# Transformer block with four mixing branches, cross-attention and convolutional feed-forward

A Trainium2 kernel in Tile, and a series of changes to it. Each change is traced through the code, then its result is given.

The kernel streams weight units through the sync queue into three `raw` slots, and `prep_one` splits each half unit into a high and a low float32r part on the scalar and vector engines. `chunk_tm` and `chunk_fm` pull halves in a fixed order with `next_half` and accumulate three products per block in PSUM, in the `mm` or `sd` pool. After a half they call `step()`, which resumes each generator in `active` once, so attention, recurrence, normalisation and gating code is interleaved with the projections in program order. Activations live in 32 `g` slots and 8 `h` slots. Semaphores are generated from the traced reads and writes, and a tile's slot is given back after its last traced access.

## The inputs

The reference program's inputs, by name, type and shape:

~~~text
x: float32 [1, 256, 2048]
mem: float32 [1, 256, 2048]
w_in: float32 [1, 2048, 13080]
nsa_cmp_pos: float32 [1, 2, 32, 64]
nsa_cmp_w: float32 [1, 2, 32, 64, 64]
hgrn_lb_logits: float32 [1, 512]
hgrn_norm_g: float32 [1, 512]
pool_w: float32 [1, 4, 128, 128]
pool_scale: float32 [1, 512]
sg_ln_g: float32 [1, 512]
sg_ln_b: float32 [1, 512]
sg_w: float32 [1, 4, 128, 128]
sg_b: float32 [1, 4, 128]
w_branch: float32 [1, 4, 512, 2048]
w_mix_out: float32 [1, 2048, 2048]
ln_mix_g: float32 [1, 2048]
ln_mix_b: float32 [1, 2048]
mem_ln_g: float32 [2048]
mem_ln_b: float32 [2048]
xattn_q: float32 [1, 2048, 512]
xattn_k: float32 [1, 2048, 512]
xattn_v: float32 [1, 2048, 512]
xattn_o: float32 [1, 512, 2048]
ln_x_g: float32 [1, 2048]
ln_x_b: float32 [1, 2048]
ffn_in: float32 [1, 2048, 11264]
ffn_conv_w: float32 [1, 3, 5632]
ffn_conv_b: float32 [1, 5632]
ffn_out: float32 [1, 5632, 2048]
ln_ffn_g: float32 [1, 2048]
ln_ffn_b: float32 [1, 2048]
~~~

## The kernel

This version passes the check below. Parts that the changes do not touch are left out, as marked.

~~~python
from contextlib import ExitStack
import numpy as np
import concourse.bass as bass
import concourse.tile as tile
from concourse import mybir
from concourse._compat import with_exitstack
F32 = mybir.dt.float32
F32R = mybir.dt.float32r
AF = mybir.ActivationFunctionType
ALU = mybir.AluOpType
AX = mybir.AxisListType
P = 128
T = 256
D = 2048
FF = 5632
EPS = 1e-5
ALPHA = 2.0 ** 0.25
NEG = -1e32
C_ID = 0
C_D0 = 128
C_D1 = 256
C_DC = 512
C_RM = 544
C_EPS = 545
C_MEMG = 546
C_MEMB = 562
C_MIXG = 578
C_MIXB = 594
C_LXG = 610
C_LXB = 626
C_PSC = 642
C_CW = 646
C_CB = 778
C_POS = 822
C_SEL = 886
C_END = 1014
LEVELS = (64, 32, 16, 8, 4, 2, 1)
CH_F, CH_Q, CH_I, CH_G = "hf", "hq", "hi", "hg"
@with_exitstack
def trunk_kernel(ctx: ExitStack, tc: tile.TileContext, A, out: bass.AP):
    nc = tc.nc
    ctx.enter_context(tc.manual_schedule())
    p_raw = ctx.enter_context(tc.tile_pool(name="raw", bufs=3))
    p_wh = ctx.enter_context(tc.tile_pool(name="wh", bufs=4))
    p_wl = ctx.enter_context(tc.tile_pool(name="wl", bufs=4))
    p_g = ctx.enter_context(tc.tile_pool(name="g", bufs=32))
    p_h = ctx.enter_context(tc.tile_pool(name="h", bufs=8))
    p_c = ctx.enter_context(tc.tile_pool(name="c", bufs=1))
    p_s = ctx.enter_context(tc.tile_pool(name="s", bufs=8))
    p_mm = ctx.enter_context(tc.tile_pool(name="mm", bufs=4, space=bass.MemoryType.PSUM))
    p_sd = ctx.enter_context(tc.tile_pool(name="sd", bufs=4, space=bass.MemoryType.PSUM))
    uid = [0]
    def nm(s):
        uid[0] += 1
        return f"{s}_{uid[0]}"
    def g_tile(shape, dt=F32, s="g"):
        return p_g.tile(shape, dt, tag="g", name=nm(s))
    def h_tile(shape, dt=F32, s="h"):
        return p_h.tile(shape, dt, tag="h", name=nm(s))
    def s_tile(n, s="s"):
        return p_s.tile([P, n], F32, tag=f"s{n}", name=nm(s))
    def mm_ps(s="mm"):
        return p_mm.tile([P, 512], F32, tag="mm", name=nm(s))
    def sd_ps(s="sd"):
        return p_sd.tile([P, 512], F32, tag="sd", name=nm(s))
    def rf(ap):
        return ap.bitcast(F32)
    V, S, G, PE = nc.vector, nc.scalar, nc.gpsimd, nc.tensor
    def split(h_out, l_out, src):
        S.copy(h_out, src)
        V.tensor_sub(l_out, src, rf(h_out))
# ... lines 72 to 76 left out
    XT = []
    def issue_x(k0, n):
        r = xraw[k0 // 4]
        nc.sync.dma_start(r[:, k0 % 4:k0 % 4 + n, :], A["xT"][:, k0:k0 + n, :])
    def issue_dma():
        u = st["dma"]
        if u >= len(units):
            return
        src, n = units[u]
        if u < 4:
            xraw.append(g_tile([P, 4, T], s="xtraw"))
        r = p_raw.tile([P, 4, n], F32, tag="raw", name=nm("raw"))
        rr = r.rearrange("p a n -> p (a n)")
        if u == 0:
            issue_x(0, 1)
            for q in range(4):
                nc.sync.dma_start(rr[:, q * n:(q + 1) * n], src[:, q * n:(q + 1) * n])
                if q < 3:
                    issue_x(q + 1, 1)
        else:
            if u < 4:
                issue_x(4 * u, 4)
            nc.sync.dma_start(rr, src)
        raws[u] = r
        st["dma"] += 1
    spill = set()
    def prep_one():
        i = st["prep"]
        u, hh = divmod(i, 2)
        if u >= len(units):
            return
        while st["dma"] <= u:
            issue_dma()
        n = units[u][1]
        r = raws[u]
        if i in spill:
            wh, wl = g_tile([P, 2, n], F32R, s="wh"), g_tile([P, 2, n], F32R, s="wl")
        else:
            wh = p_wh.tile([P, 2, n], F32R, tag="wh", name=nm("wh"))
            wl = p_wl.tile([P, 2, n], F32R, tag="wl", name=nm("wl"))
        if i < 8:
            x2 = g_tile([P, 2, 2, T], F32R, s="xT")
            XT.append(x2)
            step_ = 1 if i < 2 else 2
            for q in range(0, 2, step_):
                split(x2[:, q:q + step_, 0, :], x2[:, q:q + step_, 1, :], xraw[u][:, 2 * hh + q:2 * hh + q + step_, :])
                split(wh[:, q:q + step_, :], wl[:, q:q + step_, :], r[:, 2 * hh + q:2 * hh + q + step_, :])
        else:
            split(wh, wl, r[:, 2 * hh:2 * hh + 2, :])
        preps[i] = (wh, wl)
        st["prep"] += 1
        if hh == 1:
            del raws[u]
            issue_dma()
    cur = [0]
    def next_half(ahead=2):
        i = cur[0]
        cur[0] += 1
        prep_to(i + ahead)
        return preps.pop(i)
    def prep_to(i):
        while st["prep"] <= min(i, 2 * len(units) - 1):
            prep_one()
    active = []
    def step():
        for gen in list(active):
            try:
                next(gen)
            except StopIteration:
                active.remove(gen)
    def drain():
        while active:
            step()
    def tm_half(ps, X, hb, nk, w, t):
        wh, wl = w
        n = wh.shape[2]
        for j in range(2):
            first = hb == 0 and j == 0
            last = hb == nk // 2 - 1 and j == 1
            xh = X[hb][:, j, 0, t * P:(t + 1) * P]
            xl = X[hb][:, j, 1, t * P:(t + 1) * P]
            PE.matmul(ps[:, :n], xh, wh[:, j, :], start=first, stop=False)
            PE.matmul(ps[:, :n], xh, wl[:, j, :], start=False, stop=False)
            PE.matmul(ps[:, :n], xl, wh[:, j, :], start=False, stop=last)
    def skewed(parts, evac, ahead=0):
        base = cur[0]
        ws = []
        for t in range(2):
            for k, (ps, X, hb, nk, ev) in enumerate(parts):
# ... lines 166 to 172 left out
                step()
    def chunk_tm(X, nk, evac):
        ps = [mm_ps(), mm_ps()]
        for hb in range(nk // 2):
            w = next_half()
            for t in range(2):
                tm_half(ps[t], X, hb, nk, w, t)
            if hb == nk // 2 - 1:
                evac(ps)
            step()
    def chunk_fm(X, nk, evac, alloc=None):
        ps = [(alloc or mm_ps)() for _ in range(4)]
        for hb in range(nk // 2):
            wh, wl = next_half()
            for c in range(4):
                for j in range(2):
                    first = hb == 0 and j == 0
                    last = hb == nk // 2 - 1 and j == 1
                    x2 = X[hb][:, j, :, :].rearrange("p a t -> p (a t)")
                    if first:
                        PE.matmul(ps[c], wh[:, j, c * P:(c + 1) * P], x2, start=True, stop=False)
                    PE.matmul(ps[c][:, :T], wl[:, j, c * P:(c + 1) * P], X[hb][:, j, 0, :], start=False, stop=False)
                    if not first:
                        PE.matmul(ps[c], wh[:, j, c * P:(c + 1) * P], x2, start=False, stop=last)
            if hb == nk // 2 - 1:
                evac(ps)
            step()
    def fm_sum(dst, ps, scale=1.0, shape=None):
        tmp = h_tile([P, T], s="fmt")
        S.activation(tmp, ps[:, T:], AF.Copy, scale=scale)
        src, t2 = ps[:, :T], tmp[:, :]
        if shape is not None:
            src, t2 = shape(src), shape(t2)
        V.scalar_tensor_tensor(dst, src, scale, t2, op0=ALU.mult, op1=ALU.add)
    cst = p_c.tile([P, C_END], F32, tag="cst", name="cst")
    ident = cst[:, C_ID:C_ID + P]
    eps = cst[:, C_EPS:C_EPS + 1]
    def consts():
        yield
        yield
        G.dma_start(cst, A["cst"])
    def load(name, shape, s, pool=g_tile):
        t_ = pool(shape, s=s)
        G.dma_start(t_, A[name])
        return t_
    def load_row(name, n, s, pool=h_tile):
        t_ = pool([P, n], s=s)
        G.dma_start(t_, A[name].partition_broadcast(P))
        return t_
    BR = {}
    def br_alloc(n):
        BR[n] = [g_tile([P, 2, 2, T], F32R, s=f"br{n}") for _ in range(2)]
    done = set()
    hg = {}
    def hg_f(ps):
        fs = g_tile([P, 2, 512], s="hgf")
        for t in range(2):
            S.activation(fs[:, t, :], ps[t], AF.Sigmoid)
        hg["f"] = fs
    def hg_q(ps):
        hg["qk"] = [g_tile([P, 4, 2, P], s="qk") for _ in range(2)]
        for h in range(4):
            tmp = h_tile([P, T], s="fmt")
            S.copy(tmp, ps[h][:, T:])
            for t in range(2):
                V.tensor_add(hg["qk"][t][:, h, 1, :], ps[h][:, t * P:(t + 1) * P], tmp[:, t * P:(t + 1) * P])
        hg["q_ok"] = True
    def hg_i(ps):
        iv = g_tile([P, 2, 512], s="hgi")
        for t in range(2):
            S.copy(iv[:, t, :], ps[t])
        hg["i"] = iv
    def hg_g(ps):
        sg = g_tile([P, 2, 512], s="hgs")
        ng = load_row("norm_g", 512, "ng")
        for t in range(2):
            S.activation(sg[:, t, :], ps[t], AF.Silu)
            V.tensor_mul(sg[:, t, :], sg[:, t, :], ng)
        hg["sg"] = sg
    def hgrn():
        for _ in range(4):
            yield
        lg = load_row("lb_logits", 512, "lg")
        lbt = h_tile([P, 512], s="lb")
        oml = h_tile([P, 512], s="oml")
        hgm_raw = g_tile([P, 1024], s="hgmr")
        G.dma_start(hgm_raw, A["hgM"][:, 0:1024])
        hgm_raw2 = h_tile([P, 512], s="hgmr2")
        G.dma_start(hgm_raw2, A["hgM"][:, 640:1152])
        yield
        V.tensor_sub(lbt, lg, lg)
        S.activation(lbt, lbt, AF.Exp)
        yield
        V.reciprocal(oml, lbt)
        yield
        V.tensor_mul(lbt, lbt, oml)
        V.tensor_sub(lbt, lbt, lbt)
        V.tensor_scalar(oml, lbt, -1.0, 1.0, op0=ALU.mult, op1=ALU.add)
        hgm = g_tile([P, 1024], F32R, s="hgm")
        G.tensor_copy(hgm, hgm_raw)
        hgm2 = h_tile([P, 512], F32R, s="hgm2")
        G.tensor_copy(hgm2, hgm_raw2)
        hmask = load("hgmask", [P, 8, P], "hmask")
        yield
        while "f" not in hg:
            yield
        fs = hg["f"]
# ... lines 280 to 304 left out
        def stage_a(h, t):
            x = g_tile([P, 8, P], s="X")
            for q in range(2):
                pe = sd_ps()
                for k, w in enumerate((lh, ll)):
                    c0 = t * P + q * 512
                    lhsT = w[:, t, h * P:(h + 1) * P]
                    rhs = hgm[:, c0:c0 + 512] if c0 + 512 <= 1024 else hgm2
                    PE.matmul(pe, lhsT, rhs, start=k == 0, stop=k == 1)
                S.activation(x[:, 4 * q:4 * q + 4, :], pe.rearrange("p (l t) -> p l t", l=4), AF.Exp)
            b = qk[t][:, h, :, :]
            ci, l0 = (0, 1) if t == 0 else (7, 0)
            V.tensor_mul(x[:, ci, :], x[:, ci, :], b[:, t, :])
            for n, m in enumerate(LEVELS):
                v = bass.AP(tensor=b.tensor, offset=b.offset, ap=[list(b.ap[0]), [2 * m, P // (2 * m)], [P + m, 2], [1, m]])
                xv = x[:, l0 + n, :].rearrange("p (b two m) -> p b two m", two=2, m=m)
                V.tensor_tensor(xv, xv, v, op=ALU.mult)
            xs[h, t] = (x, ci, l0)
        def stage_b(h, t):
            x, ci, l0 = xs[h, t]
            pm = g_tile([P, 8, P], s="Pm")
            for q in range(2):
                pp = sd_ps()
                for r in range(4):
                    n = 4 * q + r
                    o = pp[:, r * P:(r + 1) * P]
                    if n < 7:
                        PE.matmul(o, x[:, l0 + n, :], x[:, l0 + n, :], start=True, stop=True)
                    else:
                        PE.matmul(o, qk[t][:, h, 0, :], qk[t][:, h, 1, :], start=True, stop=True)
                V.tensor_mul(pm[:, 4 * q:4 * q + 4, :], pp.rearrange("p (l t) -> p l t", l=4), hmask[:, 4 * q:4 * q + 4, :])
            a = h_tile([P, 3, P], s="At") if t == 0 else at[h]
            at[h] = a
            V.tensor_reduce(out=a[:, t, :], in_=pm.rearrange("p l t -> p t l"), axis=AX.X, op=ALU.add)
            if t == 1:
                x0, c0, _ = xs[h, 0]
                pc = sd_ps()
                PE.matmul(pc[:, :P], x0[:, c0, :], x[:, ci, :], start=True, stop=True)
                S.copy(a[:, 2, :], pc[:, :P])
                del xs[h, 0], xs[h, 1]
        ot = [None, None]
        while "i" not in hg or "sg" not in hg:
            yield
        iv, sg = hg["i"], hg["sg"]
        on = g_tile([P, 2, 512], s="hgo")
        hss = s_tile(8, "hss")
        def stage_c(h):
            a = at[h]
            po = sd_ps()
            hs = slice(h * P, (h + 1) * P)
            PE.matmul(po[:, :P], a[:, 0, :], iv[:, 0, hs], start=True, stop=True)
            PE.matmul(po[:, P:2 * P], a[:, 2, :], iv[:, 0, hs], start=True, stop=False)
            PE.matmul(po[:, P:2 * P], a[:, 1, :], iv[:, 1, hs], start=False, stop=True)
            S.copy(on[:, :, hs], po[:, :2 * P].rearrange("p (t c) -> p t c", t=2))
            sq = h_tile([P, 2, P], s="sq")
            for t in range(2):
                S.activation(sq[:, t, :], on[:, t, hs], AF.Square, accum_out=hss[:, 2 * h + t:2 * h + t + 1])
        its = [(h, t) for h in range(4) for t in range(2)]
        for n, (h, t) in enumerate(its):
            stage_a(h, t)
            yield
            stage_b(h, t)
            if t == 1:
                yield
                stage_c(h)
        yield
        br_alloc(1)
        hr = s_tile(8, "hr")
        V.tensor_scalar(hr, hss, 1.0 / P, EPS, op0=ALU.mult, op1=ALU.add)
        S.activation(hr, hr, AF.Sqrt)
        V.reciprocal(hr, hr)
        for t in range(2):
            for h in range(4):
                hs = slice(h * P, (h + 1) * P)
                V.scalar_tensor_tensor(on[:, t, hs], on[:, t, hs], hr[:, 2 * h + t:2 * h + t + 1], sg[:, t, hs], op0=ALU.mult, op1=ALU.mult)
        yield
        for t in range(2):
            pt = sd_ps()
            for h in range(4):
                PE.transpose(pt[:, h * P:(h + 1) * P], on[:, t, h * P:(h + 1) * P], ident)
            for q in range(2):
                o = BR[1][q]
                split(o[:, :, 0, t * P:(t + 1) * P], o[:, :, 1, t * P:(t + 1) * P],
                      pt[:, q * 256:(q + 1) * 256].rearrange("p (j t) -> p j t", j=2))
            yield
        done.add(1)
    ns = {}
    def ns_kv(ps):
# ... lines 393 to 404 left out
    def ns_q(ps):
        qt = g_tile([P, 4, T], s="nq")
        for j in range(4):
            fm_sum(qt[:, j, :], ps[j], scale=0.125)
        ns["q"] = qt
    def ns_v(ps):
        vp = ns["vp"]
        gs = s_tile(48, "gs")
        for t in range(2):
            pv = ps[t][:, :T].rearrange("p (b g e) -> p b g e", b=2, g=2)
            for g in range(2):
                S.copy(vp[:, t, :, g, 64 * g:64 * g + 64], pv[:, :, g, :])
            S.activation(gs[:, 24 * t:24 * t + 24], ps[t][:, T:T + 24], AF.Sigmoid)
        gv = gs[:, 0:24].rearrange("p (j n g) -> p j n g", j=4, n=3)[:, :, 0, :]
        V.tensor_scalar(gv, gv, cst[:, C_RM:C_RM + 1], None, op0=ALU.mult)
        ns["gs"] = gs
    def nsa_pre():
        ns["kb"] = g_tile([P, 2, 2, T], s="kb")
        G.memset(ns["kb"], 0.0)
        yield
        ns["vp"] = g_tile([P, 2, 2, 2, P], s="vp")
        G.memset(ns["vp"], 0.0)
        ns["kcb"] = p_c.tile([P, 2, 16], F32, tag="kcb", name="kcb")
        G.memset(ns["kcb"], 0.0)
        yield
    def nsa():
# ... lines 431 to 512 left out
        def stage_s(j, t):
            n = P * (t + 1)
            dd = cst[:, C_D0:C_D0 + P] if t == 0 else cst[:, C_D1:C_D1 + T]
            sp = g_tile([P, 4, n], s="S")
            mx = s_tile(4, "mx")
            sm = s_tile(4, "sm4")
            lhsT = qt[:, j, t * P:(t + 1) * P]
            for b in range(2 - (t == 0)):
                ps = sd_ps()
                if t == 0:
                    PE.matmul(ps, lhsT, kbv[:, :, 0:P], start=True, stop=True)
                    for g in range(2):
                        V.scalar_tensor_tensor(sp[:, g::2, :], dd.unsqueeze(1).to_broadcast([P, 2, P]), 2.0 ** -(4 * g + j + 1),
                                               ps.rearrange("p (b g s) -> p b g s", b=2, g=2)[:, :, g, :], op0=ALU.mult, op1=ALU.add)
                else:
                    PE.matmul(ps, lhsT, kb[:, b, :, :].rearrange("p g s -> p (g s)"), start=True, stop=True)
                    for g in range(2):
                        V.scalar_tensor_tensor(sp[:, 2 * b + g, :], dd, 2.0 ** -(4 * g + j + 1), ps[:, g * T:(g + 1) * T], op0=ALU.mult, op1=ALU.add)
            V.tensor_reduce(out=mx, in_=sp, axis=AX.X, op=ALU.max, negate=True)
            for n_ in range(4):
                S.activation(sp[:, n_, :], sp[:, n_, :], AF.Exp, bias=mx[:, n_:n_ + 1], accum_out=sm[:, n_:n_ + 1])
            V.reciprocal(sm, sm)
            c0 = 24 * t + 6 * j + 2
            V.tensor_mul(sm, sm, gs[:, c0:c0 + 4])
            for n_ in range(4):
                V.tensor_scalar(sp[:, n_, :], sp[:, n_, :], sm[:, n_:n_ + 1], None, op0=ALU.mult)
            pr[j, t] = sp
        pts = {}
        def stage_t(j, t):
            sp = pr.pop((j, t))
            pt_s = g_tile([P, t + 1, 4, P], s="PT")
            for k in range(t + 1):
                pt = sd_ps()
                for n_ in range(4):
                    PE.transpose(pt[:, n_ * P:(n_ + 1) * P], sp[:, n_, k * P:(k + 1) * P], ident)
                if k == 0:
                    S.copy(pt_s[:, k, :, :], pt.rearrange("p (n t) -> p n t", n=4))
                else:
                    V.tensor_copy(pt_s[:, k, :, :], pt.rearrange("p (n t) -> p n t", n=4))
            pts[j, t] = pt_s
        def stage_o(j, t):
            pt_s = pts.pop((j, t))
            po = sd_ps()
            k_ = 0
            tot = 4 * (t + 1) + 1
            for k in range(t + 1):
                for n_ in range(4):
                    b, g = divmod(n_, 2)
                    PE.matmul(po[:, :P], vp[:, k, b, g, :], pt_s[:, k, n_, :], start=k_ == 0, stop=False)
                    k_ += 1
            PE.matmul(po[:, :P], vcb[:, j, :], pcts[t], start=False, stop=True)
            o = BR[0][j // 2]
            split(o[:, j % 2, 0, t * P:(t + 1) * P], o[:, j % 2, 1, t * P:(t + 1) * P], po[:, :P])
        its = [(j, t) for t in range(2) for j in range(4)]
        for n in range(len(its) + 2):
            if n >= 2:
                stage_o(*its[n - 2])
            if 1 <= n <= len(its):
                stage_t(*its[n - 1])
            yield
            if n < len(its):
                stage_s(*its[n])
            yield
        done.add(0)
    pl = {}
    def pl_c(ps):
        c = g_tile([P, 2, 512], s="plc")
        for t in range(2):
            S.copy(c[:, t, :], ps[t])
        pl["c"] = c
    def pool_mix():
        bands = []
        for i in range(2):
            b = g_tile([P, 2, 384], s="band")
            G.dma_start(b, A["band"][:, 2 * i:2 * i + 2, :])
            bands.append(b)
        pw = load("pool_w", [P, 4, P], "pw", pool=h_tile)
        while "c" not in pl or 0 not in done:
            yield
        c = pl["c"]
# ... lines 593 to 612 left out
    def sg_v(ps):
        v = g_tile([P, 2, 512], s="sgv")
        for t in range(2):
            S.activation(v[:, t, :], ps[t], AF.Gelu_apprx_tanh)
        sgs["v"] = v
    def sg_u(ps):
        u = g_tile([P, 4, T], s="sgu")
        for c in range(4):
            fm_sum(u[:, c, :], ps[c])
        S.activation(u, u, AF.Gelu_apprx_tanh)
        sgs["u"] = u
# ... lines 624 to 679 left out
    MT = []
    def to_fm(tm, dst):
        for t in range(2):
            pt = sd_ps()
            for k in range(4):
                PE.transpose(pt[:, k * P:(k + 1) * P], tm[:, t, k * P:(k + 1) * P], ident)
            for q in range(2):
                o = dst[q]
                split(o[:, :, 0, t * P:(t + 1) * P], o[:, :, 1, t * P:(t + 1) * P],
                      pt[:, q * 256:(q + 1) * 256].rearrange("p (j t) -> p j t", j=2))
            yield
    def merge(dc, m, k, n):
        sig = g_tile([P, 2, 512], s="sig")
        def ev_gate(ps):
            for t in range(2):
                S.activation(sig[:, t, :], ps[t], AF.Sigmoid)
        def ev_y(ps):
            for t in range(2):
                if k == 0:
                    V.tensor_mul(m[:, t, :], ps[t], sig[:, t, :])
                else:
                    V.tensor_mul(sig[:, t, :], ps[t], sig[:, t, :])
                    V.tensor_add(m[:, t, :], m[:, t, :], sig[:, t, :])
# ... lines 703 to 706 left out
    for dc in range(4):
# ... lines 708 to 711 left out
        MT += dst
        active.append(to_fm(m, dst))
    drain()
    def ln_stats(stt, t):
        mv = s_tile(2, "mv")
        V.bn_aggr(mv, stt[:, t, :, :].rearrange("p a b -> p (a b)"))
        rs = s_tile(1, "rs")
        S.activation(rs, mv[:, 1:2], AF.Sqrt, bias=eps)
        V.reciprocal(rs, rs)
        nmr = s_tile(1, "nmr")
        V.tensor_scalar(nmr, mv[:, 0:1], rs, -1.0, op0=ALU.mult, op1=ALU.mult)
        return rs, nmr, mv
    def fm_ln(z, stt, cg, cb, dst):
        for t in range(2):
            rs, nmr, _ = ln_stats(stt, t)
            S.activation(z[0][:, t, :], z[0][:, t, :], AF.Identity, bias=nmr, scale=rs)
            yield
            for n in range(4):
                if n < 3:
                    S.activation(z[n + 1][:, t, :], z[n + 1][:, t, :], AF.Identity, bias=nmr, scale=rs)
                pt = sd_ps()
                for k in range(4):
                    PE.transpose(pt[:, k * P:(k + 1) * P], z[n][:, t, k * P:(k + 1) * P], ident)
                full = h_tile([P, 4, P], s="lnf")
                for k in range(4):
                    c = 4 * n + k
                    V.tensor_scalar(full[:, k, :], pt[:, k * P:(k + 1) * P], cst[:, cg + c:cg + c + 1], cst[:, cb + c:cb + c + 1],
                                    op0=ALU.mult, op1=ALU.add)
                yield
                for q in range(2):
                    o = dst[2 * n + q]
                    split(o[:, :, 0, t * P:(t + 1) * P], o[:, :, 1, t * P:(t + 1) * P], full[:, 2 * q:2 * q + 2, :])
                yield
    def tm_ln(z, stt, t, gain, dst, wait):
        gg, bb = gain
        rs, nmr, _ = ln_stats(stt, t)
        def norm(n):
            h, r = divmod(n, 2)
            zz = z[n][:, t, :]
            S.activation(zz, zz, AF.Identity, bias=nmr, scale=rs)
            V.tensor_mul(zz, zz, gg[h][:, 512 * r:512 * r + 512])
            G.tensor_add(zz, zz, bb[h][:, 512 * r:512 * r + 512])
        norm(0)
        for _ in range(wait):
            yield
        for n in range(4):
            if n < 3:
                norm(n + 1)
            pt = sd_ps()
            for k in range(4):
                PE.transpose(pt[:, k * P:(k + 1) * P], z[n][:, t, k * P:(k + 1) * P], ident)
            for q in range(2):
                o = dst[2 * n + q]
                split(o[:, :, 0, t * P:(t + 1) * P], o[:, :, 1, t * P:(t + 1) * P],
                      pt[:, q * 256:(q + 1) * 256].rearrange("p (j t) -> p j t", j=2))
            yield
    def load_gain(i):
        res = []
        for k in range(2):
            row = []
            for h in range(2):
                t_ = g_tile([P, 1024], s="gain")
                G.dma_start(t_, A["lnv"][2 * i + k, 1024 * h:1024 * h + 1024].partition_broadcast(P))
                row.append(t_)
            res.append(row)
        return res
    def new_x(k, s):
        return [g_tile([P, 2, 2, T], F32R, s=s) for _ in range(k)]
    MEMT = []
    def mem_gen():
        mt = []
        stt = s_tile(48, "stt")
        stv = stt.rearrange("p (t n s) -> p t n s", t=2, n=4)
        for n in range(4):
            t_ = g_tile([P, 2, 512], s="mem")
            G.dma_start(t_, A["memr"][n])
            mt.append(t_)
        yield
        yield
        for n in range(4):
            for t in range(2):
                V.bn_stats(stv[:, t, n, :], mt[n][:, t, :])
            yield
        MEMT.extend(new_x(8, "memT"))
        yield from fm_ln(mt, stv, C_MEMG, C_MEMB, MEMT)
    def residual(z, stv, done_t):
        def ev(ps, n, t):
            V.scalar_tensor_tensor(z[n][:, t, :], z[n][:, t, :], ALPHA, ps, op0=ALU.mult, op1=ALU.add)
            V.bn_stats(stv[:, t, n, :], z[n][:, t, :])
            if n == 3:
                done_t(t)
        return ev
    def residual_chunks(X, nk, z, stv, done_t, ahead=0):
        ev = residual(z, stv, done_t)
        nh = nk // 2
        todo = [(n, hb) for n in range(4) for hb in range(nh)]
        banks = {}
        for n, hb in todo[:-4]:
            if hb == 0:
                banks[n] = [mm_ps(), mm_ps()]
            w = next_half()
            for t in range(2):
                tm_half(banks[n][t], X, hb, nk, w, t)
            if hb == nh - 1:
                for t in range(2):
                    ev(banks[n][t], n, t)
            step()
        for n, hb in todo[-4:]:
            if n not in banks:
                banks[n] = [mm_ps(), mm_ps()]
        skewed([(banks[n], X, hb, nk, n if hb == nh - 1 else None) for n, hb in todo[-4:]], ev, ahead)
    def new_stats():
        stt = s_tile(48, "stt")
        return stt.rearrange("p (t n s) -> p t n s", t=2, n=4)
    z = []
    for n in range(4):
        t_ = g_tile([P, 2, 512], s="xr")
        G.dma_start(t_, A["xr"][n])
        z.append(t_)
    active.append(mem_gen())
    gain1 = load_gain(0)
    stv = new_stats()
    X1 = []
    def ln1(t):
        if t == 0:
            X1.extend(new_x(8, "x1T"))
        active.append(tm_ln(z, stv, t, gain1, X1, (5, 5)[t]))
    residual_chunks(MT, 16, z, stv, ln1)
    kt = g_tile([P, 4, T], s="kT")
    qx = g_tile([P, 4, T], s="qxT")
    def ev_to(dst):
        def ev(ps):
            for h in range(4):
                fm_sum(dst[:, h, :], ps[h])
        return ev
    chunk_fm(MEMT, 16, ev_to(kt))
    drain()
    chunk_fm(X1, 16, ev_to(qx))
    va = {}
    OX = new_x(2, "oxT")
    xscale = 128.0 ** -0.5
    def xattn():
        pps = []
        for t in range(2):
            pr = g_tile([P, 4, T], s="xP")
            mx = s_tile(4, "mx")
            sm = s_tile(4, "sm4")
            for q in range(2):
                sp = sd_ps()
                for r in range(2):
                    h = 2 * q + r
                    PE.matmul(sp[:, r * T:(r + 1) * T], qx[:, h, t * P:(t + 1) * P], kt[:, h, :], start=True, stop=True)
                V.tensor_reduce(out=mx[:, 2 * q:2 * q + 2], in_=sp.rearrange("p (r m) -> p r m", r=2), axis=AX.X, op=ALU.max)
                V.tensor_scalar(mx[:, 2 * q:2 * q + 2], mx[:, 2 * q:2 * q + 2], -xscale, None, op0=ALU.mult)
                for r in range(2):
                    h = 2 * q + r
                    S.activation(pr[:, h, :], sp[:, r * T:(r + 1) * T], AF.Exp, bias=mx[:, h:h + 1], scale=xscale, accum_out=sm[:, h:h + 1])
            V.reciprocal(sm, sm)
            for h in range(4):
                V.tensor_scalar(pr[:, h, :], pr[:, h, :], sm[:, h:h + 1], None, op0=ALU.mult)
            pps.append(pr)
            yield
        pvs = []
        for t in range(2):
            pr = pps[t]
            pt_s = g_tile([P, 2, 4, P], s="xPT")
            for k in range(2):
                pt = sd_ps()
                for h in range(4):
                    PE.transpose(pt[:, h * P:(h + 1) * P], pr[:, h, k * P:(k + 1) * P], ident)
                S.copy(pt_s[:, k, :, :], pt.rearrange("p (h t) -> p h t", h=4))
            pvs.append(pt_s)
            yield
        while "v" not in va:
            yield
        vx = va["v"]
        for t in range(2):
            po = sd_ps()
            for h in range(4):
                for k in range(2):
                    PE.matmul(po[:, h * P:(h + 1) * P], vx[:, k, h * P:(h + 1) * P], pvs[t][:, k, h, :], start=k == 0, stop=k == 1)
            for q in range(2):
                o = OX[q]
                split(o[:, :, 0, t * P:(t + 1) * P], o[:, :, 1, t * P:(t + 1) * P],
                      po[:, q * 256:(q + 1) * 256].rearrange("p (j t) -> p j t", j=2))
            yield
    def ev_v(ps):
        vx = g_tile([P, 2, 512], s="vx")
        for t in range(2):
            S.copy(vx[:, t, :], ps[t])
        va["v"] = vx
    active.append(xattn())
    chunk_tm(MEMT, 16, ev_v)
    gain2 = load_gain(1)
    stv2 = new_stats()
    drain()
    X2 = []
    def ln2(t):
        if t == 0:
            X2.extend(new_x(8, "x2T"))
        active.append(tm_ln(z, stv2, t, gain2, X2, (4, 4)[t]))
    first = cur[0] + 4
    spill.update(range(first, first + 4))
    residual_chunks(OX, 4, z, stv2, ln2, ahead=4)
    UT = {}
    def ffn_gate(ps, c, gall):
        for k in range(4):
            f = 4 * c + k
            gt = h_tile([P, T + 2], s="gt")
            G.memset(gt[:, 0:2], 0.0)
            fm_sum(gt[:, 2:], ps[k])
            yield
            ac = h_tile([P, T], s="ac")
            cw = C_CW + 3 * f
            V.tensor_scalar(ac, gt[:, 0:T], cst[:, cw:cw + 1], cst[:, C_CB + f:C_CB + f + 1], op0=ALU.mult, op1=ALU.add)
            V.scalar_tensor_tensor(ac, gt[:, 1:T + 1], cst[:, cw + 1:cw + 2], ac, op0=ALU.mult, op1=ALU.add)
            V.scalar_tensor_tensor(ac, gt[:, 2:T + 2], cst[:, cw + 2:cw + 3], ac, op0=ALU.mult, op1=ALU.add)
            S.activation(gall[:, k, :], ac, AF.Silu)
            yield
    def ffn_up(ps, c, gall):
        for k in range(4):
            f = 4 * c + k
            u = h_tile([P, T], s="uf")
            fm_sum(u, ps[k])
            yield
            V.tensor_mul(u, u, gall[:, k, :])
            o = ut(f)
            split(o[:, f % 2, 0, :], o[:, f % 2, 1, :], u)
            yield
    def ut(f):
        if f // 2 not in UT:
            UT[f // 2] = g_tile([P, 2, 2, T], F32R, s="uT")
        return UT[f // 2]
    def ffn(c):
        gall = g_tile([P, 4, T], s="gall")
        chunk_fm(X2, 16, lambda ps: active.append(ffn_gate(ps, c, gall)))
        chunk_fm(X2, 16, lambda ps: active.append(ffn_up(ps, c, gall)), alloc=sd_ps)
    def up_first(up, gall):
        ps = [mm_ps(), mm_ps()]
        skewed([(ps, X2, hb, 16, None) for hb in range(4)], None)
        for hb in range(4, 8):
            w = next_half()
            for t in range(2):
                tm_half(ps[t], X2, hb, 16, w, t)
                if hb == 7:
                    S.copy(up[:, t, :], ps[t])
            step()
        def rest():
            yield
            for k in range(4):
                pt = mm_ps()
                for t in range(2):
                    PE.transpose(pt[:, t * P:(t + 1) * P], up[:, t, k * P:(k + 1) * P], ident)
                S.copy(upT[:, k, :], pt[:, :T])
                yield
            while not fin:
                yield
            for k in range(4):
                V.tensor_mul(upT[:, k, :], upT[:, k, :], gall[:, k, :])
                o = ut(k)
                split(o[:, k % 2, 0, :], o[:, k % 2, 1, :], upT[:, k, :])
                yield
        fin = []
        upT = g_tile([P, 4, T], s="upT")
        active.append(rest())
        def gate0(ps):
            def go():
                yield from ffn_gate(ps, 0, gall)
                fin.append(1)
            active.append(go())
        chunk_fm(X2, 16, gate0, alloc=sd_ps)
    up_first(g_tile([P, 2, 512], s="up0"), g_tile([P, 4, T], s="gall"))
    for n in range(4):
        nc.sync.dma_start(A["x2"][n], z[n])
    for c in range(1, 11):
        ffn(c)
    drain()
    z = []
    for n in range(4):
        t_ = g_tile([P, 2, 512], s="xr2")
        G.dma_start(t_, A["x2"][n])
        z.append(t_)
    gain3 = load_gain(2)
    stv3 = new_stats()
    def ln3(t):
        def go():
            rs, nmr, mv = ln_stats(stv3, t)
            for n in range(4):
                h, r = divmod(n, 2)
                zz = z[n][:, t, :]
                gg, bb = (gain3[k][h][:, 512 * r:512 * r + 512] for k in range(2))
                if n % 2:
                    S.activation(zz, zz, AF.Identity, bias=nmr, scale=rs)
                    G.tensor_mul(zz, zz, gg)
                    G.tensor_add(zz, zz, bb)
                else:
                    V.scalar_tensor_tensor(zz, zz, mv[:, 0:1], gg, op0=ALU.subtract, op1=ALU.mult)
                    V.scalar_tensor_tensor(zz, zz, rs, bb, op0=ALU.mult, op1=ALU.add)
                (S if n % 2 else nc.sync).dma_start(out[t * P:(t + 1) * P, n * 512:(n + 1) * 512], zz)
                if t == 0:
                    yield
        active.append(go())
    residual_chunks(UT, 44, z, stv3, ln3)
    drain()
def _shape_constants():
    p = np.arange(P)
    s = np.arange(T)
    c = np.zeros((P, C_MEMG), np.float32)
    c[:, C_ID:C_ID + P] = np.eye(P)
    d0 = p[:, None] - s[None, :P]
    c[:, C_D0:C_D0 + P] = np.where(d0 >= 0, -d0, NEG)
    d1 = P + p[:, None] - s[None, :]
    c[:, C_D1:C_D1 + T] = np.where(d1 >= 0, -d1, NEG)
    for t in range(2):
        dc = P * t + p[:, None] - (16 * np.arange(15)[None, :] + 31)
        c[:, C_DC + 16 * t:C_DC + 16 * t + 15] = np.where(dc >= 0, -dc, NEG)
        c[:, C_DC + 16 * t + 15] = NEG
    c[:, C_RM] = p >= 31
    c[:, C_EPS] = EPS
    hm = np.zeros((P, 9, P), np.float32)
    u, t = p[:, None], p[None, :]
    hm[:, 0] = u > t
    hm[:, 8] = u <= t
# ... lines 1035 to 1055 left out
    return c, hm.reshape(P, 1152), mask, band, vm
def _units(w, cols):
    k = w.shape[0]
    return np.ascontiguousarray(w[:, cols].reshape(k // 512, 4, P, -1).transpose(0, 2, 1, 3))
def _layout(i):
    L = {}
# ... lines 1062 to 1065 left out
    b0, c0, d0, m0 = 1304, 3352, 3864, 4888
    def blk(o):
        return np.arange(o, o + 512)
    seq = []
    for cols in (blk(b0 + 512), blk(b0), blk(b0 + 1024), blk(b0 + 1536), np.concatenate([kv[0], kv[1], kv[2], kv[4]])):
        seq.append(_units(w_in, cols))
    L["wv"] = _units(w_in, np.concatenate([kv[3], kv[5], gcols])).reshape(4, P, -1)
    for cols in (qcols, blk(d0 + 512), blk(d0), blk(c0)):
        seq.append(_units(w_in, cols))
    wb = i["w_branch"][0]
    arows = np.arange(512).reshape(2, 4, 64).transpose(1, 0, 2).reshape(-1)
    for dc in range(4):
        for n in (1, 0, 2, 3):
            seq.append(_units(w_in, blk(m0 + n * D + dc * 512)))
            w = wb[n][arows] if n == 0 else wb[n]
            seq.append(_units(w, blk(dc * 512)))
    for n in range(4):
        seq.append(_units(i["w_mix_out"][0], blk(n * 512)))
    seq.append(_units(i["xattn_k"][0], blk(0)))
    seq.append(_units(i["xattn_q"][0], blk(0)))
    seq.append(_units(i["xattn_v"][0], blk(0)))
    for n in range(4):
        seq.append(_units(i["xattn_o"][0], blk(n * 512)))
    fi = i["ffn_in"][0]
    for c in range(11):
        pair = [_units(fi, blk(c * 512)), _units(fi, blk(FF + c * 512))]
        seq += pair if c else pair[::-1]
    for n in range(4):
        seq.append(_units(i["ffn_out"][0], blk(n * 512)))
    L["wa"] = np.concatenate(seq, 0).reshape(-1, P, 2048)
    L["xT"] = np.ascontiguousarray(i["x"][0].T.reshape(16, P, T).transpose(1, 0, 2))
    L["xr"] = np.ascontiguousarray(i["x"][0].reshape(2, P, 4, 512).transpose(2, 1, 0, 3))
    L["memr"] = np.ascontiguousarray(i["mem"][0].reshape(2, P, 4, 512).transpose(2, 1, 0, 3))
    cst, hm, mask, band, vm = _shape_constants()
    sel = np.zeros((P, P), np.float32)
    sel[:16] = np.tile(np.eye(16, dtype=np.float32), 8)
    def pv(a):
        return a.reshape(-1, P).T
    cw = i["ffn_conv_w"][0].reshape(3, 44, P).transpose(2, 1, 0).reshape(P, 132)
    pos = i["nsa_cmp_pos"][0]
    pos = np.concatenate([pos, pos], 2).transpose(2, 0, 1).reshape(P, 64)
    L["cst"] = np.ascontiguousarray(np.concatenate([
        cst, pv(i["mem_ln_g"]), pv(i["mem_ln_b"]), pv(i["ln_mix_g"][0]), pv(i["ln_mix_b"][0]), pv(i["ln_x_g"][0]), pv(i["ln_x_b"][0]),
        pv(i["pool_scale"][0]), cw, pv(i["ffn_conv_b"][0]), pos, sel], 1))
# ... lines 1110 to 1124 left out
def _unit_list(A):
    u = [(A["wa"][k], 512) for k in range(A["wa"].shape[0])]
    return u[:20] + [(A["wv"][k], 280) for k in range(4)] + u[20:]
def kernel(**inputs):
# ... lines 1129 to 1134 left out
    for name, a in lay.items():
        arrays[f"in_{name}"] = a
        A[name] = nc.dram_tensor(f"in_{name}", a.shape, mybir.dt.from_np(a.dtype), kind="ExternalInput").ap()
    A["units"] = _unit_list(A)
    A["x2"] = nc.dram_tensor("x2_scratch", (4, P, 2, 512), F32, kind="Internal").ap()
    out = nc.dram_tensor("out_0", (T, D), F32, kind="ExternalOutput").ap()
# ... lines 1141 to 1145 left out
~~~

## The check

Each version is built for the chip and then run in the instruction-level simulator with its race detector on. The run must end, and the outputs must be finite and agree with the reference within bounds. A version can fail by a data race (a PSUM bank conflict among them), a semaphore race, a deadlock, NaN or inf, wrong values, a read of memory that it has not written, or a refusal by the build. The simulator fills memory that was never written with NaN and refuses most reads of bytes that still belong to an earlier tile. Tile gives a tile its slot at its first write; tiles of one tag take their slots in the order in which the code first writes them, while other ready work may be reordered; a deadlock over slots is found when the kernel is built.

## Change 1, to the kernel above

~~~diff
--- before.py
+++ after.py
@@ -208,9 +208,9 @@
     ident = cst[:, C_ID:C_ID + P]
     eps = cst[:, C_EPS:C_EPS + 1]
     def consts():
-        yield
-        yield
-        G.dma_start(cst, A["cst"])
+        while st["dma"] < 4:
+            yield
+        nc.sync.dma_start(cst, A["cst"])
     def load(name, shape, s, pool=g_tile):
         t_ = pool(shape, s=s)
         G.dma_start(t_, A[name])
@@ -250,9 +250,10 @@
             V.tensor_mul(sg[:, t, :], sg[:, t, :], ng)
         hg["sg"] = sg
     def hgrn():
-        for _ in range(4):
-            yield
-        lg = load_row("lb_logits", 512, "lg")
+        while st["dma"] < 5:
+            yield
+        lg = h_tile([P, 512], s="lg")
+        nc.sync.dma_start(lg, A["lb_logits"].partition_broadcast(P))
         lbt = h_tile([P, 512], s="lb")
         oml = h_tile([P, 512], s="oml")
         hgm_raw = g_tile([P, 1024], s="hgmr")
~~~

The loads of `cst` and `lb_logits` move from the gpsimd queue to the sync queue, and each now waits for a count in `st["dma"]` instead of a fixed number of yields. Two things are to be checked: whether `cst` is written in program order before the first instruction that reads it, and whether the `h` slot `lg` takes is free without any weight load queued behind it on sync.

`next_half` calls `prep_to(i + 2)`, and `prep_one` ends with `issue_dma()` whenever `hh == 1`. The fourth call (i = 3) prepares half 5, the second of unit 2, so `st["dma"]` is then at least 4; the sixth (i = 5) prepares half 7 and makes it at least 5. The `step()` after i = 3 lets `consts` write `cst`, which has its own slot in `p_c`. The first block of `wa` has eight halves, so its evacuation comes at i = 7, and `hgrn` cannot pass `while "f" not in hg` before then. The printed readers of `ident`, `eps` and `C_RM` are traced after that evacuation, behind the write.

At i = 5 no evacuation has run, so `fm_sum`, `hg_q` and `hg_g` hold no `h` tile. `lg` takes a free slot of eight; `lbt`, `oml`, `hgm_raw2` and `hgm2` bring the count to at most five. The `lg` load waits for no release. Weight loads behind it wait only for `raw` slots, which splits traced earlier give back, so the queue moves on.

Verdict: it passes the check.

Result: the version passed the check.

## Change 2, on top of change 1

~~~diff
--- before.py
+++ after.py
@@ -257,9 +257,9 @@
         lbt = h_tile([P, 512], s="lb")
         oml = h_tile([P, 512], s="oml")
         hgm_raw = g_tile([P, 1024], s="hgmr")
-        G.dma_start(hgm_raw, A["hgM"][:, 0:1024])
+        nc.sync.dma_start(hgm_raw, A["hgM"][:, 0:1024])
         hgm_raw2 = h_tile([P, 512], s="hgmr2")
-        G.dma_start(hgm_raw2, A["hgM"][:, 640:1152])
+        nc.sync.dma_start(hgm_raw2, A["hgM"][:, 640:1152])
         yield
         V.tensor_sub(lbt, lg, lg)
         S.activation(lbt, lbt, AF.Exp)
@@ -565,11 +565,11 @@
             o = BR[0][j // 2]
             split(o[:, j % 2, 0, t * P:(t + 1) * P], o[:, j % 2, 1, t * P:(t + 1) * P], po[:, :P])
         its = [(j, t) for t in range(2) for j in range(4)]
-        for n in range(len(its) + 2):
-            if n >= 2:
-                stage_o(*its[n - 2])
-            if 1 <= n <= len(its):
-                stage_t(*its[n - 1])
+        for n in range(len(its) + 3):
+            if n >= 3:
+                stage_o(*its[n - 3])
+            if 2 <= n < len(its) + 2:
+                stage_t(*its[n - 2])
             yield
             if n < len(its):
                 stage_s(*its[n])
@@ -845,7 +845,20 @@
             for h in range(4):
                 fm_sum(dst[:, h, :], ps[h])
         return ev
+    def v_half(lo, hi):
+        for hb in range(lo, hi):
+            w = next_half()
+            for t in range(2):
+                tm_half(psv[t], MEMT, hb, 16, w, t)
+            if hb == 7:
+                vx = g_tile([P, 2, 512], s="vx")
+                for t in range(2):
+                    S.copy(vx[:, t, :], psv[t])
+                va["v"] = vx
+            step()
     chunk_fm(MEMT, 16, ev_to(kt))
+    psv = [sd_ps(), sd_ps()]
+    v_half(0, 4)
     drain()
     chunk_fm(X1, 16, ev_to(qx))
     va = {}
@@ -896,13 +909,8 @@
                 split(o[:, :, 0, t * P:(t + 1) * P], o[:, :, 1, t * P:(t + 1) * P],
                       po[:, q * 256:(q + 1) * 256].rearrange("p (j t) -> p j t", j=2))
             yield
-    def ev_v(ps):
-        vx = g_tile([P, 2, 512], s="vx")
-        for t in range(2):
-            S.copy(vx[:, t, :], ps[t])
-        va["v"] = vx
     active.append(xattn())
-    chunk_tm(MEMT, 16, ev_v)
+    v_half(4, 8)
     gain2 = load_gain(1)
     stv2 = new_stats()
     drain()
~~~

The `hgM` loads move to the sync queue, `stage_t` and `stage_o` trail `stage_s` by one more round, and the xattn V projection is split around the Q projection through `v_half`. Two things are to be checked: whether `_layout` places weight units in `wa` in the order `v_half` and `chunk_fm(X1, ...)` consume them, and whether the `sd` slots beside `psv` suffice until its copy.

`_layout` appends `xattn_k`, `xattn_q` and `xattn_v` in that order. Each has 2048 rows, so `_units` gives four units, which `prep_one` cuts into eight halves, and `next_half` hands halves out by `cur[0]` alone. `chunk_fm(MEMT, 16, ev_to(kt))` takes the K halves. `v_half(0, 4)` then takes Q halves 0 to 3 and multiplies them with `MEMT[0]` to `MEMT[3]` into `psv`. `chunk_fm(X1, 16, ev_to(qx))` takes Q halves 4 to 7 and V halves 0 to 3; `v_half(4, 8)` takes V halves 4 to 7. All are [P, 2, 512], so no shape check objects. `vx` mixes Q and V weights, and so does `qx`.

`psv` keeps two of the four `sd` slots until `S.copy(vx[:, t, :], psv[t])`. Meanwhile `xattn` takes `sp` and `pt` tiles whose readers are traced in the same resume, and `po` is taken only once `va["v"]` exists. Two slots serve them. The kernel therefore ends, and the false `qx` and `vx` pass through `xattn` into `out`.

Verdict: it gives wrong values.

Result: the version gave wrong values.

~~~text
output 0 (1, 256, 2048): relative error 1.285e+00 (under 2e-2 is asked for); farthest at (0, 196, 843): 3.2446682453155518 for -3.0445592403411865
~~~

## Change 3, to the kernel above

~~~diff
--- before.py
+++ after.py
@@ -256,9 +256,9 @@
         lbt = h_tile([P, 512], s="lb")
         oml = h_tile([P, 512], s="oml")
         hgm_raw = g_tile([P, 1024], s="hgmr")
-        G.dma_start(hgm_raw, A["hgM"][:, 0:1024])
+        nc.sync.dma_start(hgm_raw, A["hgM"][:, 0:1024])
         hgm_raw2 = h_tile([P, 512], s="hgmr2")
-        G.dma_start(hgm_raw2, A["hgM"][:, 640:1152])
+        nc.sync.dma_start(hgm_raw2, A["hgM"][:, 640:1152])
         yield
         V.tensor_sub(lbt, lg, lg)
         S.activation(lbt, lbt, AF.Exp)
@@ -364,9 +364,11 @@
             stage_a(h, t)
             yield
             stage_b(h, t)
-            if t == 1:
-                yield
-                stage_c(h)
+            if n >= 3 and t == 1:
+                stage_c(h - 1)
+        yield
+        yield
+        stage_c(3)
         yield
         br_alloc(1)
         hr = s_tile(8, "hr")
@@ -564,11 +566,11 @@
             o = BR[0][j // 2]
             split(o[:, j % 2, 0, t * P:(t + 1) * P], o[:, j % 2, 1, t * P:(t + 1) * P], po[:, :P])
         its = [(j, t) for t in range(2) for j in range(4)]
-        for n in range(len(its) + 2):
-            if n >= 2:
-                stage_o(*its[n - 2])
-            if 1 <= n <= len(its):
-                stage_t(*its[n - 1])
+        for n in range(len(its) + 3):
+            if n >= 3:
+                stage_o(*its[n - 3])
+            if 2 <= n < len(its) + 2:
+                stage_t(*its[n - 2])
             yield
             if n < len(its):
                 stage_s(*its[n])
~~~

The `hgM` loads move to the sync queue, `stage_c` runs one head later, and `stage_t` and `stage_o` trail `stage_s` by one more round. Two things are to be checked: whether the eight `h` slots hold each `at[h]` until its later `stage_c` without a wait cycle, and whether the 32 `g` slots hold the additional `S` tile kept in `pr`.

`stage_b(h, 0)` takes `at[h]`, `stage_b(h, 1)` reuses it, and `stage_c(h - 1)` follows in the same resume. `at[h + 1]` is first written after that, so two such tiles are live together, never three. With `hgm2` and `sq`, or later `kc`, `vc` and `sq` or one `fm_sum` tile, that makes at most five of eight `h` slots. The matmuls of `stage_c` need an `sd` slot, `iv` and `a`, and no new `h` tile, so they release `at[h - 1]` without waiting for a later one.

In round n, `stage_t(*its[n - 2])` stands before `stage_s(*its[n])`, so `pr` holds two `S` tiles instead of one, and `pts` holds one `PT`. `ns_q` writes `qt` at half 55, while `hgrn` needs 14 yields after its four blocks end at half 31, so its stage tiles are gone. Beside the three stand eight `XT` tiles, `kb`, `vp`, `qt`, four in `BR[0]` and `BR[1]`, two `band` tiles and `c`, `v`, `u`: 23 of 32 in the printed lines. `stage_t` releases an `S` with one `sd` slot and its `PT`, so nothing circles.

Verdict: it passes the check.

Result: the version passed the check.

## Change 4, on top of change 3

This one passes the check and is taken as given; a later change starts from it.

~~~diff
--- before.py
+++ after.py
@@ -99,7 +99,8 @@
             nc.sync.dma_start(rr, src)
         raws[u] = r
         st["dma"] += 1
-    spill = set()
+    deep = 290
+    spill = {i for i in range(8, deep) if i % 3 == 2}
     def prep_one():
         i = st["prep"]
         u, hh = divmod(i, 2)
@@ -129,9 +130,11 @@
             del raws[u]
             issue_dma()
     cur = [0]
-    def next_half(ahead=2):
+    def next_half(ahead=None):
         i = cur[0]
         cur[0] += 1
+        if ahead is None:
+            ahead = 4 if 8 <= i < deep - 4 else 2
         prep_to(i + ahead)
         return preps.pop(i)
     def prep_to(i):
@@ -208,9 +211,9 @@
     ident = cst[:, C_ID:C_ID + P]
     eps = cst[:, C_EPS:C_EPS + 1]
     def consts():
-        yield
-        yield
-        G.dma_start(cst, A["cst"])
+        while st["dma"] < 4:
+            yield
+        nc.sync.dma_start(cst, A["cst"])
     def load(name, shape, s, pool=g_tile):
         t_ = pool(shape, s=s)
         G.dma_start(t_, A[name])
@@ -250,9 +253,10 @@
             V.tensor_mul(sg[:, t, :], sg[:, t, :], ng)
         hg["sg"] = sg
     def hgrn():
-        for _ in range(4):
-            yield
-        lg = load_row("lb_logits", 512, "lg")
+        while st["dma"] < 5:
+            yield
+        lg = h_tile([P, 512], s="lg")
+        nc.sync.dma_start(lg, A["lb_logits"].partition_broadcast(P))
         lbt = h_tile([P, 512], s="lb")
         oml = h_tile([P, 512], s="oml")
         hgm_raw = g_tile([P, 1024], s="hgmr")
@@ -846,7 +850,20 @@
             for h in range(4):
                 fm_sum(dst[:, h, :], ps[h])
         return ev
+    def v_half(lo, hi):
+        for hb in range(lo, hi):
+            w = next_half()
+            for t in range(2):
+                tm_half(psv[t], MEMT, hb, 16, w, t)
+            if hb == 7:
+                vx = g_tile([P, 2, 512], s="vx")
+                for t in range(2):
+                    S.copy(vx[:, t, :], psv[t])
+                va["v"] = vx
+            step()
     chunk_fm(MEMT, 16, ev_to(kt))
+    psv = [sd_ps(), sd_ps()]
+    v_half(0, 4)
     drain()
     chunk_fm(X1, 16, ev_to(qx))
     va = {}
@@ -897,13 +914,8 @@
                 split(o[:, :, 0, t * P:(t + 1) * P], o[:, :, 1, t * P:(t + 1) * P],
                       po[:, q * 256:(q + 1) * 256].rearrange("p (j t) -> p j t", j=2))
             yield
-    def ev_v(ps):
-        vx = g_tile([P, 2, 512], s="vx")
-        for t in range(2):
-            S.copy(vx[:, t, :], ps[t])
-        va["v"] = vx
     active.append(xattn())
-    chunk_tm(MEMT, 16, ev_v)
+    v_half(4, 8)
     gain2 = load_gain(1)
     stv2 = new_stats()
     drain()
@@ -987,7 +999,6 @@
         nc.sync.dma_start(A["x2"][n], z[n])
     for c in range(1, 11):
         ffn(c)
-    drain()
     z = []
     for n in range(4):
         t_ = g_tile([P, 2, 512], s="xr2")
@@ -1002,14 +1013,15 @@
                 h, r = divmod(n, 2)
                 zz = z[n][:, t, :]
                 gg, bb = (gain3[k][h][:, 512 * r:512 * r + 512] for k in range(2))
-                if n % 2:
-                    S.activation(zz, zz, AF.Identity, bias=nmr, scale=rs)
-                    G.tensor_mul(zz, zz, gg)
-                    G.tensor_add(zz, zz, bb)
-                else:
+                if n == 0:
                     V.scalar_tensor_tensor(zz, zz, mv[:, 0:1], gg, op0=ALU.subtract, op1=ALU.mult)
                     V.scalar_tensor_tensor(zz, zz, rs, bb, op0=ALU.mult, op1=ALU.add)
-                (S if n % 2 else nc.sync).dma_start(out[t * P:(t + 1) * P, n * 512:(n + 1) * 512], zz)
+                else:
+                    S.activation(zz, zz, AF.Identity, bias=nmr, scale=rs)
+                    e = G if n == 2 else V
+                    e.tensor_mul(zz, zz, gg)
+                    e.tensor_add(zz, zz, bb)
+                nc.sync.dma_start(out[t * P:(t + 1) * P, n * 512:(n + 1) * 512], zz)
                 if t == 0:
                     yield
         active.append(go())
@@ -1084,8 +1096,8 @@
     for n in range(4):
         seq.append(_units(i["w_mix_out"][0], blk(n * 512)))
     seq.append(_units(i["xattn_k"][0], blk(0)))
-    seq.append(_units(i["xattn_q"][0], blk(0)))
-    seq.append(_units(i["xattn_v"][0], blk(0)))
+    wv = _units(i["xattn_v"][0], blk(0))
+    seq += [wv[:2], _units(i["xattn_q"][0], blk(0)), wv[2:]]
     for n in range(4):
         seq.append(_units(i["xattn_o"][0], blk(n * 512)))
     fi = i["ffn_in"][0]
~~~

## Change 5, on top of change 4

~~~diff
--- before.py
+++ after.py
@@ -738,25 +738,14 @@
                 pt = sd_ps()
                 for k in range(4):
                     PE.transpose(pt[:, k * P:(k + 1) * P], z[n][:, t, k * P:(k + 1) * P], ident)
-                full = h_tile([P, 4, P], s="lnf")
-                for k in range(4):
-                    c = 4 * n + k
-                    V.tensor_scalar(full[:, k, :], pt[:, k * P:(k + 1) * P], cst[:, cg + c:cg + c + 1], cst[:, cb + c:cb + c + 1],
-                                    op0=ALU.mult, op1=ALU.add)
                 yield
-                for q in range(2):
-                    o = dst[2 * n + q]
-                    split(o[:, :, 0, t * P:(t + 1) * P], o[:, :, 1, t * P:(t + 1) * P], full[:, 2 * q:2 * q + 2, :])
+                affine_split(pt, n, t, cg, cb, dst)
                 yield
-    def tm_ln(z, stt, t, gain, dst, wait):
-        gg, bb = gain
+    def tm_ln(z, stt, t, cg, cb, dst, wait):
         rs, nmr, _ = ln_stats(stt, t)
         def norm(n):
-            h, r = divmod(n, 2)
             zz = z[n][:, t, :]
             S.activation(zz, zz, AF.Identity, bias=nmr, scale=rs)
-            V.tensor_mul(zz, zz, gg[h][:, 512 * r:512 * r + 512])
-            G.tensor_add(zz, zz, bb[h][:, 512 * r:512 * r + 512])
         norm(0)
         for _ in range(wait):
             yield
@@ -766,11 +755,26 @@
             pt = sd_ps()
             for k in range(4):
                 PE.transpose(pt[:, k * P:(k + 1) * P], z[n][:, t, k * P:(k + 1) * P], ident)
-            for q in range(2):
-                o = dst[2 * n + q]
-                split(o[:, :, 0, t * P:(t + 1) * P], o[:, :, 1, t * P:(t + 1) * P],
-                      pt[:, q * 256:(q + 1) * 256].rearrange("p (j t) -> p j t", j=2))
-            yield
+            affine_split(pt, n, t, cg, cb, dst)
+            yield
+    def affine_split(pt, n, t, cg, cb, dst):
+        full = h_tile([P, 4, P], s="lnf")
+        for k in range(4):
+            c = 4 * n + k
+            S.activation(full[:, k, :], pt[:, k * P:(k + 1) * P], AF.Identity, bias=cst[:, cb + c:cb + c + 1], scale=cst[:, cg + c:cg + c + 1])
+        for q in range(2):
+            o = dst[2 * n + q]
+            split(o[:, :, 0, t * P:(t + 1) * P], o[:, :, 1, t * P:(t + 1) * P], full[:, 2 * q:2 * q + 2, :])
+    def tm_affine(z, i):
+        gg, bb = load_gain(i)
+        yield
+        for t in range(2):
+            for n in range(4):
+                h, r = divmod(n, 2)
+                zz = z[n][:, t, :]
+                G.tensor_mul(zz, zz, gg[h][:, 512 * r:512 * r + 512])
+                G.tensor_add(zz, zz, bb[h][:, 512 * r:512 * r + 512])
+                yield
     def load_gain(i):
         res = []
         for k in range(2):
@@ -835,13 +839,12 @@
         G.dma_start(t_, A["xr"][n])
         z.append(t_)
     active.append(mem_gen())
-    gain1 = load_gain(0)
     stv = new_stats()
     X1 = []
     def ln1(t):
         if t == 0:
             X1.extend(new_x(8, "x1T"))
-        active.append(tm_ln(z, stv, t, gain1, X1, (5, 5)[t]))
+        active.append(tm_ln(z, stv, t, C_MIXG, C_MIXB, X1, (5, 5)[t]))
     residual_chunks(MT, 16, z, stv, ln1)
     kt = g_tile([P, 4, T], s="kT")
     qx = g_tile([P, 4, T], s="qxT")
@@ -865,6 +868,7 @@
     psv = [sd_ps(), sd_ps()]
     v_half(0, 4)
     drain()
+    active.append(tm_affine(z, 0))
     chunk_fm(X1, 16, ev_to(qx))
     va = {}
     OX = new_x(2, "oxT")
@@ -916,14 +920,13 @@
             yield
     active.append(xattn())
     v_half(4, 8)
-    gain2 = load_gain(1)
     stv2 = new_stats()
     drain()
     X2 = []
     def ln2(t):
         if t == 0:
             X2.extend(new_x(8, "x2T"))
-        active.append(tm_ln(z, stv2, t, gain2, X2, (4, 4)[t]))
+        active.append(tm_ln(z, stv2, t, C_LXG, C_LXB, X2, (4, 4)[t]))
     first = cur[0] + 4
     spill.update(range(first, first + 4))
     residual_chunks(OX, 4, z, stv2, ln2, ahead=4)
@@ -995,8 +998,11 @@
             active.append(go())
         chunk_fm(X2, 16, gate0, alloc=sd_ps)
     up_first(g_tile([P, 2, 512], s="up0"), g_tile([P, 4, T], s="gall"))
-    for n in range(4):
-        nc.sync.dma_start(A["x2"][n], z[n])
+    def save():
+        yield from tm_affine(z, 1)
+        for n in range(4):
+            nc.sync.dma_start(A["x2"][n], z[n])
+    active.append(save())
     for c in range(1, 11):
         ffn(c)
     z = []
@@ -1013,15 +1019,14 @@
                 h, r = divmod(n, 2)
                 zz = z[n][:, t, :]
                 gg, bb = (gain3[k][h][:, 512 * r:512 * r + 512] for k in range(2))
-                if n == 0:
+                if n % 2:
+                    S.activation(zz, zz, AF.Identity, bias=nmr, scale=rs)
+                    G.tensor_mul(zz, zz, gg)
+                    G.tensor_add(zz, zz, bb)
+                else:
                     V.scalar_tensor_tensor(zz, zz, mv[:, 0:1], gg, op0=ALU.subtract, op1=ALU.mult)
                     V.scalar_tensor_tensor(zz, zz, rs, bb, op0=ALU.mult, op1=ALU.add)
-                else:
-                    S.activation(zz, zz, AF.Identity, bias=nmr, scale=rs)
-                    e = G if n == 2 else V
-                    e.tensor_mul(zz, zz, gg)
-                    e.tensor_add(zz, zz, bb)
-                nc.sync.dma_start(out[t * P:(t + 1) * P, n * 512:(n + 1) * 512], zz)
+                (S if n % 2 else nc.sync).dma_start(out[t * P:(t + 1) * P, n * 512:(n + 1) * 512], zz)
                 if t == 0:
                     yield
         active.append(go())
@@ -1096,8 +1101,8 @@
     for n in range(4):
         seq.append(_units(i["w_mix_out"][0], blk(n * 512)))
     seq.append(_units(i["xattn_k"][0], blk(0)))
-    wv = _units(i["xattn_v"][0], blk(0))
-    seq += [wv[:2], _units(i["xattn_q"][0], blk(0)), wv[2:]]
+    seq.append(_units(i["xattn_q"][0], blk(0)))
+    seq.append(_units(i["xattn_v"][0], blk(0)))
     for n in range(4):
         seq.append(_units(i["xattn_o"][0], blk(n * 512)))
     fi = i["ffn_in"][0]
~~~

LayerNorm gain and bias move into `affine_split` for the transposed copies and `tm_affine` for `z`, while the `ln3` engine assignment and the xattn weight order in `_layout` return to earlier forms. Two things are to be checked: whether `tm_ln` has transposed every part of `z` before `tm_affine` rewrites it, and whether the order of units in `wa` matches what `v_half` and `chunk_fm(X1, ...)` consume.

`drain()` stands directly before `active.append(tm_affine(z, 0))`, so both `tm_ln` generators of `ln1` have traced their transposes. For the second norm each `tm_ln` needs eight resumes. `up_first` calls `step()` four times in `for hb in range(4, 8)` and eight times in its `chunk_fm`, at least twelve in all, before `active.append(save())`. Every transpose of `z` precedes the `G.tensor_mul` that rewrites it.

`_layout` now appends `xattn_k`, `xattn_q` and `xattn_v`, four units or eight halves each, and `next_half` pops halves in that order. After the K projection `v_half(0, 4)` pops Q halves 0 to 3 and accumulates them with `MEMT[0]` to `MEMT[3]` in `psv`. `chunk_fm(X1, 16, ev_to(qx))` pops Q halves 4 to 7 for `X1[0]` to `X1[3]`, then V halves 0 to 3 for `X1[4]` to `X1[7]`. `v_half(4, 8)` pops V halves 4 to 7. Every half is [P, 2, 512], so the build accepts all of it. `qx` and `vx` are sums over the wrong matrices, and `xattn` carries them into `z` and `out`.

Verdict: it gives wrong values.

Result: the version gave wrong values.

~~~text
output 0 (1, 256, 2048): relative error 1.285e+00 (under 2e-2 is asked for); farthest at (0, 196, 843): 3.244669198989868 for -3.0445592403411865
~~~

## Change 6, to the kernel above

~~~diff
--- before.py
+++ after.py
@@ -959,7 +959,7 @@
         def rest():
             yield
             for k in range(4):
-                pt = mm_ps()
+                pt = sd_ps()
                 for t in range(2):
                     PE.transpose(pt[:, t * P:(t + 1) * P], up[:, t, k * P:(k + 1) * P], ident)
                 S.copy(upT[:, k, :], pt[:, :T])
~~~

In `up_first`, the tile `pt` that `rest` uses for its transposes comes from the `sd` PSUM pool instead of the `mm` pool. Two things are to be checked: whether each `pt` can get an `sd` slot while `chunk_fm(X2, 16, gate0, alloc=sd_ps)` has its `ps` tiles open, and whether `S.copy` into `upT` finishes before a bank used by `pt` is written again.

`chunk_fm(X2, 16, gate0, alloc=sd_ps)` takes four `sd` tiles as `ps` and writes all four at hb = 0. The pool has `bufs=4`, so no slot remains. Their first readers are the `fm_sum` calls in `ffn_gate`, which `gate0` starts at hb = 7. `active.append(rest())` stands before this `chunk_fm`: the `step()` after hb = 0 brings `rest` to its first `yield`, and the one after hb = 1 runs `pt = sd_ps()` and puts a `PE.transpose` ahead of the matmuls of hb = 2 to 7. Under `tc.manual_schedule()` the traced order is taken as the issue order, and the Trainium skill's page "TensorE: Matmul & The Clock Gate" states that matmuls start in program order.

The transpose waits for a fifth `sd` slot. A slot is freed by `fm_sum`, `fm_sum` needs the matmuls of hb = 7, and those stand behind the transpose. Splitting stops, the three `raw` slots stay held, and the next weight load waits as well. `S.copy(upT[:, k, :], pt[:, :T])` would guard the bank, but its transpose never starts.

Verdict: it deadlocks.

Result: the version deadlocked.

~~~text
DeadlockException: Deadlock detected!
Tile sd_1339_7637 (needed by I-7638, InstMatmult from kernel.py::964) is waiting for a slot of tag 'sd' of pool 'sd' (bufs=4); all of that tag's slots are held by sd_1330_7591, sd_1331_7592, sd_1332_7593, sd_1333_7594.
Tile raw_1357_7761 (needed by I-7762, InstDMACopy from kernel.py::99) is waiting for a slot of tag 'raw' of pool 'raw' (bufs=3); all of that tag's slots are held by raw_1338_7619, raw_1345_7669, raw_1352_7719.
If the tiles on a line above must be live at the same time, raise bufs= for their tag or give some of them another tag.
  line 1141, in kernel: with _tile.TileContext(nc) as tc:
~~~

## Change 7, to the kernel above

~~~diff
--- before.py
+++ after.py
@@ -1000,14 +1000,15 @@
                 h, r = divmod(n, 2)
                 zz = z[n][:, t, :]
                 gg, bb = (gain3[k][h][:, 512 * r:512 * r + 512] for k in range(2))
-                if n % 2:
-                    S.activation(zz, zz, AF.Identity, bias=nmr, scale=rs)
-                    G.tensor_mul(zz, zz, gg)
-                    G.tensor_add(zz, zz, bb)
-                else:
+                if n == 0:
                     V.scalar_tensor_tensor(zz, zz, mv[:, 0:1], gg, op0=ALU.subtract, op1=ALU.mult)
                     V.scalar_tensor_tensor(zz, zz, rs, bb, op0=ALU.mult, op1=ALU.add)
-                (S if n % 2 else nc.sync).dma_start(out[t * P:(t + 1) * P, n * 512:(n + 1) * 512], zz)
+                else:
+                    S.activation(zz, zz, AF.Identity, bias=nmr, scale=rs)
+                    e = G if n == 2 else V
+                    e.tensor_mul(zz, zz, gg)
+                    e.tensor_add(zz, zz, bb)
+                nc.sync.dma_start(out[t * P:(t + 1) * P, n * 512:(n + 1) * 512], zz)
                 if t == 0:
                     yield
         active.append(go())
@@ -1082,8 +1083,8 @@
     for n in range(4):
         seq.append(_units(i["w_mix_out"][0], blk(n * 512)))
     seq.append(_units(i["xattn_k"][0], blk(0)))
-    seq.append(_units(i["xattn_q"][0], blk(0)))
-    seq.append(_units(i["xattn_v"][0], blk(0)))
+    wv = _units(i["xattn_v"][0], blk(0))
+    seq += [wv[:2], _units(i["xattn_q"][0], blk(0)), wv[2:]]
     for n in range(4):
         seq.append(_units(i["xattn_o"][0], blk(n * 512)))
     fi = i["ffn_in"][0]
~~~

The `ln3` normalisation is redistributed over the vector, scalar and gpsimd engines with all output stores on sync, and `_layout` places the xattn Q weights between two halves of the V weights. Two things are to be checked: whether each `zz` is complete before its store to `out` reads it, and whether the order of units in `wa` matches what `chunk_fm(X1, ...)` and `chunk_tm(MEMT, ...)` consume.

For n = 0 two `V.scalar_tensor_tensor` calls write `zz` in place: subtract the mean, multiply by `gg`, multiply by `rs`, add `bb`. For n = 1 to 3 `S.activation` applies `rs` and `nmr`, then `e.tensor_mul` and `e.tensor_add` follow, with e = G at n = 2 and V otherwise. The store on sync is traced after the last of these and reads the same `zz`, so it waits for that writer.

`seq += [wv[:2], _units(i["xattn_q"][0], blk(0)), wv[2:]]` puts two V units, four Q units and two V units behind the K units. A unit is two halves, and `next_half` pops them in sequence. `chunk_fm(X1, 16, ev_to(qx))` takes eight: V halves 0 to 3 for `X1[0]` to `X1[3]`, then Q halves 0 to 3 for `X1[4]` to `X1[7]`. `chunk_tm(MEMT, 16, ev_v)` takes Q halves 4 to 7 for `MEMT[0]` to `MEMT[3]`, then V halves 4 to 7. All shapes agree, so nothing refuses them. `qx` and `vx` are built from mixed matrices, and the cross-attention adds a false term to `z`.

Verdict: it gives wrong values.

Result: the version gave wrong values.

~~~text
output 0 (1, 256, 2048): relative error 1.287e+00 (under 2e-2 is asked for); farthest at (0, 33, 30): -4.35781717300415 for 2.7967209815979004
~~~
